# Hybrid layer of mLSTM, differential attention, memory cross-attention and feed-forward

A Trainium2 kernel in Tile, and a series of changes to it. Each change is traced through the code, then its result is given.

The kernel splits fp32 operands into high and low float32r parts and forms most products from three matmuls (`mm3`), accumulating in PSUM tiles of the tags `acc` and `sm`. Projection work is written as generators on the queue of `Weave`. The attention loop pumps that queue between its own steps, and short callbacks are deferred by `W.later`. Intermediate results such as `g_d`, `rq_d`, `oT_d` and `kv_d` go through DRAM tiles and are loaded again later. Tile derives the semaphores and the slot releases from the recorded accesses, while the tensor engine keeps the order in which the code is traced.

## The inputs

The reference program's inputs, by name, type and shape:

~~~text
x: float32 [1, 1024, 1024]
mem: float32 [1, 256, 1024]
positions: int32 [1, 1024]
w_in: float32 [1, 1024, 8200]
b_in: float32 [1, 8200]
conv_w: float32 [1, 4, 1024]
conv_b: float32 [1, 1024]
ml_norm_w: float32 [1, 1024]
lam_q1: float32 [1, 64]
lam_k1: float32 [1, 64]
lam_q2: float32 [1, 64]
lam_k2: float32 [1, 64]
da_norm_w: float32 [1, 1024]
w_proj_a: float32 [1, 1024, 1024]
w_proj_b: float32 [1, 1024, 1024]
w_mix_out: float32 [1, 1024, 1024]
ln1_g: float32 [1, 1024]
ln1_b: float32 [1, 1024]
w_xq: float32 [1, 1024, 1024]
w_xk: float32 [1, 1024, 1024]
w_xv: float32 [1, 1024, 1024]
w_xo: float32 [1, 1024, 1024]
ln2_g: float32 [1, 1024]
ln2_b: float32 [1, 1024]
w_ffn_gate: float32 [1, 1024, 2816]
w_ffn_up: float32 [1, 1024, 2816]
w_ffn_down: float32 [1, 2816, 1024]
ln3_g: float32 [1, 1024]
ln3_b: float32 [1, 1024]
~~~

## The kernel

This version passes the check below. Parts that the changes do not touch are left out, as marked.

~~~python
import heapq
import math
from collections import deque
from contextlib import ExitStack
import numpy as np
import concourse.bass as bass
import concourse.tile as tile
from concourse import mybir
from concourse._compat import with_exitstack
F = mybir.dt.float32
R = mybir.dt.float32r
I32 = mybir.dt.int32
AF = mybir.ActivationFunctionType
OP = mybir.AluOpType
AX = mybir.AxisListType
PSUM = bass.MemoryType.PSUM
DRAM = bass.MemoryType.DRAM
T = 1024
D = 1024
KT = 8
FT = 22
NQ = FT // 2
PLAN_L = (("s", "v"), None)
ALPHA = 2.0 ** 0.25
LAM_INIT = 0.8 - 0.6 * math.exp(-0.3 * 0)
EPS = 1e-5
BIG = 1e30
NEG = -1e30
AHEAD = 200
X_AT = (3, 4, 6, 7, 9, 10, 12, 13)
NROPE = 4
NRAW = 4
AHEAD_T = 80
NG_A = 5
FILL_0 = ("P0", "V0", "G0")
FILL = (("P1", "P2", "G0"), ("V2", "P3", "q1", "G0"), ("P4", "q2", "q3", "G0", "G0"), ("V4", "P5", "q0", "G0"),
        ("P6", "G0", "G0", "G0"), ("V6", "P7", "G0"), ("G0", "h0", "h1", "h2", "h3", "v0", "v1", "v2", "v3", "Y0", "Y4"), ())
QUANTA = {"P": 32, "V": 32, "G": 16, "q": 8, "v": 8, "h": 0, "Y": 16}
PUMPS = 60
QUANTA_7 = 60
PUMP_S = 1
PUMP_T = 2
PUMP_O = 2
LAG_O = 5
LAG_ST = 8
LAG_LN = 24
NT = 6
CUT = 640
LAG_B = (25, 25)
LAG_B0 = 30
AHEAD_U = 150
LN2_POOL = (0, 1)
HALVES = (slice(0, 512), slice(512, 1024))
LAG_SM = 14
AHEAD_S = 100
class Weave:
    def __init__(self):
        self.queue = deque()
        self.cur = None
        self.done = set()
        self.t = 0
        self.due = []
        self.n = 0
    def add(self, name, gen):
        self.queue.append((name, gen))
    def later(self, quanta, fn):
        heapq.heappush(self.due, (self.t + quanta, self.n, fn))
        self.n += 1
    def step(self):
        if self.cur is None:
            if not self.queue:
                return False
# ... lines 73 to 82 left out
    def pump(self, n):
        end = self.t + n
        while self.t < end and self.step():
            pass
    def ensure(self, name):
        while name not in self.done:
            assert self.step()
    def drain(self):
        while self.step():
            pass
    def flush(self):
        while self.due:
            heapq.heappop(self.due)[2]()
def bcast(ap, n):
    return bass.AP(tensor=ap.tensor, offset=ap.offset, ap=[[0, 128], [1, n]])
@with_exitstack
def hybrid_layer(ctx: ExitStack, tc: tile.TileContext, a: dict, out: bass.AP):
    nc = tc.nc
    V, S, G, PE = nc.vector, nc.scalar, nc.gpsimd, nc.tensor
    dma = nc.sync.dma_start
    cst = ctx.enter_context(tc.tile_pool(name="cst", bufs=1))
    wp = ctx.enter_context(tc.tile_pool(name="wp", bufs=3))
    xp = ctx.enter_context(tc.tile_pool(name="xp", bufs=4))
    ps = ctx.enter_context(tc.tile_pool(name="ps", bufs=4, space=PSUM))
    dr = ctx.enter_context(tc.tile_pool(name="dr", bufs=1, space=DRAM))
    ctx.enter_context(tc.manual_schedule(engines={mybir.EngineType.PE}))
    W = Weave()
    turn = {"h": 0, "l": 0, "plan": None}
    hi_plan = ["s", "g"]
    lo_plan = ["v", "v", "v", "g"]
    def to_hi(dst, src, eng=None):
        if eng is None:
            eng = hi_plan[turn["h"] % len(hi_plan)]
            turn["h"] += 1
        if eng == "s":
            S.activation(dst, src, AF.Copy)
        elif eng == "g":
            G.tensor_scalar(dst, src, 1.0, 0.0, op0=OP.mult, op1=OP.add)
        else:
            V.tensor_copy(dst, src)
    def to_lo(dst, src, hi, eng=None):
        if eng is None:
            eng = lo_plan[turn["l"] % len(lo_plan)]
            turn["l"] += 1
        (V if eng == "v" else G).tensor_tensor(dst, src, hi.bitcast(F), op=OP.subtract)
    def mm(o, l, r, start=False, stop=False):
        PE.matmul(o, l, r, start=start, stop=stop, skip_group_check=True)
    def mm3(o, l, r, start=False, stop=False):
        mm(o, l[0], r[0], start=start)
        mm(o, l[0], r[1])
        mm(o, l[1], r[0], stop=stop)
    def load_w(src, pool=None):
        with tc.high_priority(offset=AHEAD):
            raw = (pool or wp).tile([128, 1024], F, tag="wraw", name="wraw", bufs=NRAW if pool else 3)
            n = int(np.prod(src.shape[1:]))
            dst = raw[:, :n]
            if len(src.shape) == 3:
                dst = dst.rearrange("p (k c) -> p k c", k=src.shape[1])
            dma(dst, src)
        return raw
    def split_w(src, pool=None):
        n = src.shape[-1]
        eh, el = turn["plan"] or (None, None)
        hi = (pool or wp).tile([128, 512], R, tag="whi", name="whi", bufs=6 if pool else 4)
        lo = (pool or wp).tile([128, 512], R, tag="wlo", name="wlo", bufs=6 if pool else 4)
        with tc.high_priority(offset=AHEAD):
            to_hi(hi[:, :n], src, eh)
            to_lo(lo[:, :n], src, hi[:, :n], el)
        return hi, lo
    def split_all(src, n=1024, pool=None):
        return [split_w(src[:, s:min(s + 512, n)], pool) for s in range(0, n, 512)]
    def cut(pair, c0, c1):
        return pair[0][:, c0:c1], pair[1][:, c0:c1]
    def acc_tile(name="acc"):
        return ps.tile([128, 512], F, tag="acc", name=name, bufs=3)
    def sm_tile(name="sm"):
        return ps.tile([128, 512], F, tag="sm", name=name, bufs=5)
    def g_fm(wsrc, acts, evac, pool=None, w=None):
        w = w or split_all(load_w(wsrc, pool), 1024, pool)
        for j, (ah, al) in enumerate(acts):
            n = ah.shape[-1]
            acc = acc_tile()
            for k in range(KT):
                mm3(acc[:, :n], cut(w[k // 4], (k % 4) * 128, (k % 4) * 128 + 128), (ah[:, k, :], al[:, k, :]),
                    k == 0, k == KT - 1)
                yield
            evac(j, acc)
# ... lines 170 to 184 left out
    def big4(pool, tag, bufs):
        return [(pool.tile([128, 8, 512], R, tag=tag, name="bh", bufs=bufs),
                 pool.tile([128, 8, 512], R, tag=tag, name="bl", bufs=bufs)) for _ in range(2)]
    def load_slab(dst, k, src, pool=None):
        raw = load_w(src, pool)
        for h in range(2):
            hs = slice(h * 512, (h + 1) * 512)
            to_hi(dst[h][0][:, k, :], raw[:, hs])
            to_lo(dst[h][1][:, k, :], raw[:, hs], dst[h][0][:, k, :])
    def both(acts):
        return [(acts[u // 2], (u % 2) * 256) for u in range(4)]
    def half(act):
        return [(act, 0), (act, 256)]
    kv_d = dr.tile([2, 2, 8, 128, 256], F, name="kv_d")
    qk_d = dr.tile([4, 128, 8, 256], F, name="qk_d")
    vo_d = dr.tile([4, 128, 8, 256], F, name="vo_d")
    hT_d = dr.tile([2, 8, 128, 1024], F, name="hT_d")
    oT_d = dr.tile([8, 128, 1024], F, name="oT_d")
    g_d = dr.tile([16, 128, 1024], F, name="g_d")
    rq_d = dr.tile([8, 2, 2, 128, 1024], F, name="rq_d")
    row_d = dr.tile([2, 32, 128], F, name="row_d")
    dec_d = dr.tile([1, 32], F, name="dec_d")
    xT = big4(xp, "big", 4)
    with tc.tile_pool(name="mp", bufs=1, reuse_waits="tile") as mp:
        memr = mp.tile([128, 8, 256], F, name="memr")
        mem = (mp.tile([128, 8, 256], R, name="memh"), mp.tile([128, 8, 256], R, name="meml"))
        def g_kv(i, f):
            def ev(j, acc):
                e = mp.tile([128, 2, 256], R, tag="ev", name="ev", bufs=6)
                to_hi(e[:, 0, :], acc[:, :256], "s")
                to_lo(e[:, 1, :], acc[:, :256], e[:, 0, :], "v")
                dma(kv_d[i, :, f].rearrange("a p c -> p a c"), e.bitcast(F))
            yield from g_fm(a["wxk" if i == 0 else "wxv"][f], [mem], ev, pool=mp, w=first if i + f == 0 else None)
        def g_x(k):
            load_slab(xT, k, a["xT"][:, k, :])
            yield from ()
# ... lines 221 to 226 left out
        with tc.high_priority(offset=AHEAD):
            w0 = mp.tile([128, 1024], F, tag="wraw", name="wraw", bufs=NRAW)
# ... lines 229 to 243 left out
    ident = cst.tile([128, 128], F, name="ident")
    dma(ident, a["c_ident"])
    mhalf = cst.tile([128, 8], F, name="mhalf")
    V.memset(mhalf, -0.5)
    epsc = cst.tile([128, 1], F, name="epsc")
    V.memset(epsc, EPS)
    bfm = cst.tile([128, 48], F, name="bfm")
    dma(bfm, a["b_fm"])
    ngate = cst.tile([128, 16], F, name="ngate")
    V.tensor_scalar(ngate, bfm[:, 32:48], -1.0, None, op0=OP.mult)
    dag = cst.tile([128, 8], F, name="dag")
    dma(dag, a["dag"])
    V.tensor_scalar(dag, dag, 1.0 - LAM_INIT, None, op0=OP.mult)
    invf = cst.tile([128, 2], F, name="invf")
    dma(invf, a["c_inv"])
    pio2 = cst.tile([128, 1], F, name="pio2")
    V.memset(pio2, math.pi / 2)
    nlam = cst.tile([128, 1], F, name="nlam")
    with tc.tile_pool(name="lt", bufs=1, reuse_waits="tile") as lt:
        lamv = lt.tile([128, 4, 64], F, name="lamv")
        dma(lamv, bass.AP(tensor=a["lam"].tensor, offset=a["lam"].offset, ap=[[0, 128], [64, 4], [1, 64]]))
        lsum = lt.tile([128, 2], F, name="lsum")
        lprod = lt.tile([128, 64], F, name="lprod")
# ... lines 267 to 269 left out
        lexp = lt.tile([128, 2], F, name="lexp")
# ... lines 271 to 274 left out
    rp = rope_stack.enter_context(tc.tile_pool(name="rp", bufs=1, side="right", reuse_waits="tile"))
    cmask = rp.tile([128, 512], F, name="cmask")
    dma(cmask, a["c_cmask"])
    ones = rp.tile([128, 128], R, name="ones")
    V.tensor_scalar(ones, cmask[:, 0:128], 1.0, 1.0 / 128, op0=OP.mult, op1=OP.add)
    cosT = rp.tile([128, 1024], F, tag="tab", name="cosT", bufs=2)
    sinT = rp.tile([128, 1024], F, tag="tab", name="sinT", bufs=2)
    res = {}
    with tc.tile_pool(name="ap", bufs=1, reuse_waits="tile") as A:
        ltbig = A.tile([128, 128], F, name="ltbig")
        dma(ltbig, a["c_ltbig"])
        bhalf = A.tile([128, 48], F, name="bhalf")
        V.tensor_scalar(bhalf, bfm, 0.5, None, op0=OP.mult)
        cw = A.tile([128, 32], F, name="cw")
        dma(cw, a["cw"])
        cb = A.tile([128, 8], F, name="cb")
        dma(cb, a["cb"])
        mlg = A.tile([128, 8], F, name="mlg")
        dma(mlg, a["mlg"])
        gtok = A.tile([128, 8, 8], F, name="gtok")
        bif = A.tile([32, 2], F, name="bif")
        dma(bif, a["b_if"])
        bv = A.tile([128, 1024], F, name="bv")
        dma(bv, bcast(a["b_v"], 1024))
        def g_proj_qk(h, which):
            t_ = which * 4 + h
            pad = A.tile([128, 1027], F, tag="pad", name="pad", bufs=2)
            V.memset(pad[:, 0:3], 0.0)
            def ev(j, acc):
                S.activation(pad[:, 3 + j * 512:3 + (j + 1) * 512], acc, AF.Identity, bias=bfm[:, t_:t_ + 1])
            yield from g_fm(a["wfm"][t_], xT, ev)
            y = A.tile([128, 1024], F, tag="y", name="y", bufs=4)
            V.tensor_scalar(y, pad[:, 0:1024], cw[:, t_ * 4:t_ * 4 + 1], cb[:, t_:t_ + 1], op0=OP.mult, op1=OP.add)
            for j in range(1, 4):
                V.scalar_tensor_tensor(y, pad[:, j:j + 1024], cw[:, t_ * 4 + j:t_ * 4 + j + 1], y,
                                       op0=OP.mult, op1=OP.add)
            sc = 0.5 * (128 ** -0.5 if which == 0 else 1.0)
            for j in range(2):
                th = A.tile([128, 512], F, tag="th", name="th", bufs=2)
                yj = y[:, j * 512:(j + 1) * 512]
                S.activation(th, yj, AF.Tanh, scale=0.5)
                G.tensor_scalar(th, th, sc, sc, op0=OP.mult, op1=OP.add)
                V.tensor_tensor(yj, yj, th, op=OP.mult)
            res["qk"[which], h] = y
        def g_first():
            v = A.tile([128, 8, 257], F, tag="v", name="v", bufs=2)
            G.memset(v[:, :, 256:257], 1.0)
            acc = [acc_tile() for _ in range(3)] + [sm_tile() for _ in range(5)]
            for k in range(KT):
                if k % 3 == 0:
                    raw = load_w(a["wv0"][:, k:min(k + 3, KT), :])
                w = split_w(raw[:, (k % 3) * 264:(k % 3) * 264 + 264])
                for i in range(8):
                    xh, xl = xT[i // 4]
                    c = slice((i % 4) * 128, (i % 4) * 128 + 128)
                    mm3(acc[i][:, :264], (xh[:, k, c], xl[:, k, c]), cut(w, 0, 264), k == 0, k == KT - 1)
                    if i % 2 == 1:
                        yield
            for i in range(8):
                V.tensor_tensor(v[:, i, 0:256], acc[i][:, :256], bv[:, 0:256], op=OP.add)
                S.activation(gtok[:, :, i], acc[i][:, 256:264], AF.Copy)
            res["v", 0] = v
        def g_proj_v(h):
            v = A.tile([128, 8, 257], F, tag="v", name="v", bufs=2)
            G.memset(v[:, :, 256:257], 1.0)
            def ev(u, acc):
                V.tensor_tensor(v[:, 2 * u:2 * u + 2, 0:256], acc.rearrange("p (i c) -> p i c", i=2),
                                bv[:, None, h * 256:(h + 1) * 256].to_broadcast([128, 2, 256]), op=OP.add)
            yield from g_tm(a["wvt"][h], KT, both(xT), ev)
            res["v", h] = v
        def g_proj_o(h, d):
            t_ = 8 + h * 2 + d
            og = A.tile([128, 1024], F, tag="og", name="og", bufs=3)
            def ev(j, acc):
                res["act2"] = S.activation(og[:, j * 512:(j + 1) * 512], acc, AF.Tanh, scale=0.5,
                                           bias=bhalf[:, t_:t_ + 1]).ins
            yield from g_fm(a["wfm"][t_], xT, ev)
            G.tensor_scalar(og, og, 0.5, 0.5, op0=OP.mult, op1=OP.add)
            res["o", h, d] = og
        def g_gate(i, pool, tag, bufs):
            def ev(j, acc):
                gt = pool.tile([128, 512], F, tag=tag, name="gt", bufs=bufs)
                if i < NG_A:
                    res["act2"] = S.activation(gt, acc, AF.Tanh, scale=0.5, bias=bhalf[:, 32 + i:33 + i]).ins
                elif i < 8:
                    S.activation(gt, acc, AF.Exp, scale=-1.0, bias=ngate[:, i:i + 1])
                else:
                    S.activation(gt, acc, AF.Identity, bias=bfm[:, 32 + i:33 + i])
                S.dma_start(g_d[i][:, j * 512:(j + 1) * 512], gt)
            yield from g_fm(a["wfm"][32 + i], xT, ev)
        def mlstm(h):
            q, k, v = res["q", h], res["k", h], res["v", h]
            Mb = A.tile([128, 8, 128], F, tag="Mb", name="Mb")
            dma(Mb.rearrange("p c t -> p (c t)"), bcast(row_d[0, h * 8:h * 8 + 8], 1024))
            wib = A.tile([128, 1024], F, tag="wib", name="wib")
# ... lines 370 to 372 left out
            kw = A.tile([128, 8, 128], F, tag="kw", name="kw")
            hn = A.tile([128, 8, 257], F, tag="hn", name="hn")
            pT = []
            for g in range(2):
# ... lines 377 to 380 left out
                for c in range(4):
                    cc = 4 * g + c
                    S.activation(kw[:, cc, :], tp[:, c * 128:(c + 1) * 128], AF.Copy,
                                 scale=tok[:, 32 + h * 8 + cc:33 + h * 8 + cc])
                yield 2
                sp = sm_tile("sp")
                wT = A.tile([128, 512], F, tag="wT", name="wT", bufs=2)
                for c in range(4):
                    cc = 4 * g + c
                    cs = slice(c * 128, (c + 1) * 128)
                    mm(sp[:, cs], k[:, cc * 128:(cc + 1) * 128], q[:, cc * 128:(cc + 1) * 128], c == 0, True)
                    res["act"] = S.activation(wT[:, cs], Mb[:, cc, :], AF.Exp, scale=-1.0,
                                              bias=tok[:, h * 8 + cc:h * 8 + cc + 1]).ins
                pt = A.tile([128, 512], F, tag="pT", name="pT", bufs=2)
                V.tensor_tensor(pt, sp, wT, op=OP.mult)
                pT.append(pt)
                yield 3
            C = [None]
            for cc in range(8):
                if cc < 7:
                    kv = sm_tile("kv")
                    mm(kv[:, :257], kw[:, cc, :], v[:, cc, :], True, True)
                    Cn = A.tile([128, 257], F, tag="C", name="C", bufs=3)
# ... lines 404 to 409 left out
                    yield 2
                nm = sm_tile("nm")
                mm(nm[:, :257], pT[cc // 4][:, (cc % 4) * 128:(cc % 4) * 128 + 128], v[:, cc, :], True, cc == 0)
                if cc > 0:
                    mm(nm[:, :257], wib[:, cc * 128:(cc + 1) * 128], C[cc], stop=True)
                S.activation(hn[:, cc, :], nm[:, :257], AF.Copy)
                yield 3
            st = A.tile([128, 8, 6], F, tag="st", name="st", bufs=2)
            mv = A.tile([128, 8, 2], F, tag="mv", name="mv", bufs=2)
# ... lines 419 to 422 left out
            rd = A.tile([128, 8], F, tag="rd", name="rd", bufs=2)
            V.scalar_tensor_tensor(rd, hn[:, :, 256], -1.0, hn[:, :, 256], op0=OP.mult, op1=OP.max)
            V.tensor_tensor(rd, rd, tok[:, 64 + h * 8:72 + h * 8], op=OP.max)
            V.reciprocal(rd, rd)
            rs = A.tile([128, 8], F, tag="rs", name="rs", bufs=2)
# ... lines 428 to 436 left out
            for d in range(2):
                for g in range(2):
# ... lines 439 to 441 left out
                    hs = A.tile([128, 512], F, tag="wT", name="hs", bufs=2)
                    hp = A.tile([128, 2, 512], R, tag="hst", name="hp", bufs=2)
# ... lines 444 to 449 left out
        def addA(h):
            W.add(f"v{h}", g_proj_v(h) if h else g_first())
            W.add(f"q{h}", g_proj_qk(h, 0))
            W.add(f"k{h}", g_proj_qk(h, 1))
            for d in range(2):
                W.add(f"o{h}{d}", g_proj_o(h, d))
        addA(0)
        W.ensure("v0")
        posi = A.tile([128, 1024], I32, tag="y", name="posi", bufs=4)
        dma(posi, bcast(a["pos"], 1024))
        ang = A.tile([128, 1024], F, tag="y", name="ang", bufs=4)
        V.tensor_copy(ang, posi)
        V.tensor_scalar(ang, ang, invf[:, 0:1], None, op0=OP.mult)
        nq = A.tile([128, 1024], F, tag="y", name="nq", bufs=4)
        MAGIC = 12582912.0
# ... lines 465 to 474 left out
        gall = A.tile([32, 12, 128], F, tag="hn", name="gall")
# ... lines 476 to 479 left out
        for j, g_ in enumerate((gi, gf)):
            PE.transpose(tp[:32, j * 128:(j + 1) * 128], gtok[:, 4 * j:4 * j + 4, :].rearrange("p h c -> p (h c)"), ident)
            S.activation(g_, tp[:32, j * 128:(j + 1) * 128], AF.Identity, bias=bif[:, j:j + 1])
        rowi = A.tile([4, 1024], F, tag="hst", name="rowi", bufs=2)
        dma(rowi.rearrange("h (c t) -> h c t", c=8), gi)
        gy = gall[:, 2, :]
        V.scalar_tensor_tensor(gy, gf, -1.0, gf, op0=OP.mult, op1=OP.max)
        S.activation(gy, gy, AF.Exp, scale=-1.0)
        S.activation(gy, gy, AF.Ln, bias=1.0)
        glf = gall[:, 3, :]
        V.scalar_tensor_tensor(glf, gf, 0.0, gy, op0=OP.min, op1=OP.subtract)
        rowlf = A.tile([4, 1024], F, tag="y", name="rowlf", bufs=4)
        dma(rowlf.rearrange("h (c t) -> h c t", c=8), glf)
        mext = A.tile([4, 1152], F, name="mext", tag="v", bufs=2)
        V.memset(mext[:, 127:128], 0.0)
        V.tensor_tensor_scan(mext[:, 128:], rowlf, rowi, 0.0, op0=OP.add, op1=OP.max)
        gm = gall[:, 4, :]
        dma(gm, mext[:, 128:].rearrange("h (c t) -> h c t", c=8))
        gmp = A.tile([32, 1], F, name="gmp")
# ... lines 499 to 507 left out
        gwi = gall[:, 9, :]
        S.activation(gwi, gM, AF.Exp, scale=-1.0, bias=gmp)
        gnl = A.tile([32, 1], F, name="gnl")
        V.tensor_scalar(gnl, gM[:, 127:128], -1.0, None, op0=OP.mult)
        gws = gall[:, 10, :]
        S.activation(gws, gu, AF.Exp, bias=gnl)
        gem = gall[:, 11, :]
        S.activation(gem, gm, AF.Exp, scale=-1.0)
        dma(row_d[0], gM)
        dma(row_d[1], gwi)
        dma(dec_d.rearrange("o c -> (o c)")[:, None], gwi[:, 127:128])
        decb = A.tile([128, 32], F, name="decb")
        dma(decb, bass.AP(tensor=dec_d.tensor, offset=dec_d.offset, ap=[[0, 128], [1, 32]]))
        tok = A.tile([128, 96], F, name="tok")
        W.drain()
# ... lines 523 to 536 left out
    with tc.tile_pool(name="bp", bufs=1, reuse_waits="tile") as B:
        def g_rope(h, which):
            t_ = 16 + 8 * which + h
            def ev(j, acc):
                js = slice(j * 512, (j + 1) * 512)
                raw = B.tile([128, 512], F, tag="rope", name="raw", bufs=NROPE)
                rot = B.tile([128, 512], F, tag="rope", name="rot", bufs=NROPE)
                S.activation(raw, acc, AF.Identity, bias=bfm[:, t_:t_ + 1])
                V.stream_shuffle(rot, raw, [i ^ 16 for i in range(32)])
                V.tensor_tensor(raw, raw, cosT[:, js], op=OP.mult)
                G.tensor_tensor(rot, rot, sinT[:, js], op=OP.mult)
                V.tensor_tensor(raw, raw, rot, op=OP.add)
                to_hi(rot.bitcast(R), raw, "s")
                S.dma_start(rq_d[h, which, 0][:, js], rot)
                V.tensor_tensor(raw.bitcast(R), raw, rot, op=OP.subtract)
                dma(rq_d[h, which, 1][:, js], raw)
            yield from g_fm(a["wfm"][t_], xT, ev)
        def load_qk(h):
            t = [[B.tile([128, 1024], R, tag=f"{n}{c}", name=f"{n}{c}") for c in range(2)] for n in ("Q", "K", "klo")]
            for c0, c1 in ((0, 256), (256, 512), (512, 1024)):
                for n in range(3):
                    for c in range(2):
                        src = rq_d[h, min(n, 1), max(n - 1, 0), c * 64:c * 64 + 64, c0:c1]
                        both_ = bass.AP(tensor=src.tensor, offset=src.offset,
                                        ap=[[128 * 1024 if n == 0 else 0, 2], [1024, 64], [1, c1 - c0]])
                        dma(t[n][c][:, c0:c1].bitcast(F), both_)
            return t
        def g_vB(pr):
            bvd = B.tile([128, 256], F, tag="bvd", name="bvd", bufs=1)
            dma(bvd, bcast(a["b_v"][1024 + pr * 256:1280 + pr * 256], 256))
            vh = [B.tile([128, 8, 128], R, tag="vh", name="vh", bufs=3) for _ in range(2)]
            vl = [B.tile([128, 8, 128], R, tag="vl", name="vl", bufs=3) for _ in range(2)]
            def ev(u, acc):
                vt = B.tile([128, 2, 256], F, tag="rope", name="vt", bufs=NROPE)
                V.tensor_tensor(vt, acc.rearrange("p (i c) -> p i c", i=2),
                                bvd[:, None, :].to_broadcast([128, 2, 256]), op=OP.add)
                for j in range(2):
                    s_ = vt[:, :, j * 128:(j + 1) * 128]
                    to_hi(vh[j][:, 2 * u:2 * u + 2, :], s_, "s")
                    to_lo(vl[j][:, 2 * u:2 * u + 2, :], s_, vh[j][:, 2 * u:2 * u + 2, :], "v")
            yield from g_tm(a["wvt"][4 + pr], KT, both(xT), ev)
            res["V", 2 * pr], res["V", 2 * pr + 1] = (vh[0], vl[0]), (vh[1], vl[1])
        def addB(h):
            W.add(f"Q{h}", g_rope(h, 0))
            W.add(f"K{h}", g_rope(h, 1))
        def scores(h, g, qk):
            out_ = []
            for i in (2 * g, 2 * g + 1):
# ... lines 585 to 588 left out
                e = [B.tile([128, 1024], F, tag=f"e{c}", name=f"e{c}", bufs=4 - 2 * c) for c in range(2)]
                mx = B.tile([128, 2], F, tag="mx", name="mx", bufs=3)
                su = B.tile([128, 2], F, tag="ssum", name="ssum", bufs=3)
                for c in range(2):
                    run = None
                    for j, (c0, c1) in enumerate(cuts):
                        w = c1 - c0
                        sp = sm_tile("sp")
                        qs = slice(i * 128, (i + 1) * 128)
                        mm(sp[:, :w], qk[0][c][:, qs], qk[1][c][:, c0:c1], start=True)
                        mm(sp[:, :w], qk[0][c][:, qs], qk[2][c][:, c0:c1], stop=True)
                        if j < len(cuts) - 1:
                            run = B.tile([128, 1], F, tag="run", name="run", bufs=2)
                            V.tensor_scalar(e[c][:, c0:c1], sp[:, :w], -0.125, None, op0=OP.mult, op1=OP.min,
                                            accum_out=run)
                        else:
                            V.tensor_tensor_reduce(e[c][:, c0:c1], sp[:, :w], cmask[:, 512 - w:512], scale=-0.125,
                                                   scalar=BIG if run is None else run, op0=OP.add, op1=OP.min,
                                                   accum_out=mx[:, c:c + 1])
                        yield PUMP_S
                for c in range(2):
                    S.activation(e[c][:, :n], e[c][:, :n], AF.Exp, scale=-1.0, bias=mx[:, c:c + 1],
                                 accum_out=su[:, c:c + 1])
                V.reciprocal(su, su)
                G.tensor_scalar(e[1][:, :n], e[1][:, :n], su[:, 1:2], nlam, op0=OP.mult, op1=OP.mult)
                V.scalar_tensor_tensor(e[0][:, :n], e[0][:, :n], su[:, 0:1], e[1][:, :n], op0=OP.mult, op1=OP.add)
                out_.append(e[0])
            res["a", h, g] = out_
        def values(h, g):
            ab = res.pop(("a", h, g))
            vv = res["V", h]
            op_ = sm_tile("op")
            pend = []
            def pv(kp, pair_):
                lastp = kp == g
                for kk in range(2):
                    kt = 2 * kp + kk
                    if lastp and kk == 1:
                        o, c0, c1 = op_[:, 128:256], 256, 384
                    else:
                        o, c0, c1 = op_[:, 0:256], kk * 256, kk * 256 + 256
                    mm3(o, (vv[0][:, kt, :], vv[1][:, kt, :]), cut(pair_, c0, c1), kt == 0, lastp and kk == 1)
            for kp in range(g + 1):
                tp = sm_tile("tp")
                w = 384 if kp == g else 512
                for kk in range(2):
                    kc = slice((2 * kp + kk) * 128, (2 * kp + kk + 1) * 128)
                    if kp == g and kk == 1:
                        PE.transpose(tp[:, 256:384], ab[1][:, kc], ident)
# ... lines 638 to 640 left out
                th_ = B.tile([128, 512], R, tag="ath", name="ath", bufs=3)
                tl_ = B.tile([128, 512], R, tag="atl", name="atl", bufs=2)
                with tc.high_priority(offset=AHEAD_T):
                    to_hi(th_[:, :w], tp[:, :w], "s")
                    to_lo(tl_[:, :w], tp[:, :w], th_[:, :w], "v")
# ... lines 646 to 652 left out
            sq = B.tile([128, 256], F, tag="sq", name="sq", bufs=2)
            S.activation(sq, op_[:, :256], AF.Square)
            sqp = [B.tile([128, 256], R, tag=f"sq{j}", name="sqp") for j in range(2)]
            to_hi(sqp[0], sq, "g")
            to_lo(sqp[1], sq, sqp[0], "v")
            of = B.tile([128, 256], F, tag="of", name="of", bufs=1)
            S.activation(of, op_[:, :256], AF.Copy, scale=dag[:, h:h + 1])
            def norm():
                ss = sm_tile("ss")
                mm(ss[:, :256], ones, sqp[0], start=True)
                mm(ss[:, :256], ones, sqp[1], stop=True)
                rt = B.tile([128, 256], F, tag="sq", name="rt", bufs=2)
                S.activation(rt, ss[:, :256], AF.Ln, bias=epsc)
                S.activation(rt, rt, AF.Exp, scale=-0.5)
                G.tensor_tensor(of, of, rt, op=OP.mult)
                W.later(LAG_ST, lambda: dma(oT_d[h][:, g * 256:(g + 1) * 256], of))
            W.later(LAG_O, norm)
            yield PUMP_O
        def kv_pair(i, h):
            with tc.high_priority(offset=AHEAD):
                hi = B.tile([128, 512], R, tag="kvh", name="kvh", bufs=2)
                lo = B.tile([128, 512], R, tag="kvl", name="kvl", bufs=2)
                for j, t_ in enumerate((hi, lo)):
                    dma(t_.bitcast(F).rearrange("p (d c) -> p d c", d=2),
                        kv_d[i, j, 2 * h:2 * h + 2].rearrange("d p c -> p d c"))
            return hi, lo
        def spill(acc, dst):
            e = B.tile([128, 512], F, tag="rope", name="ev", bufs=NROPE)
            S.activation(e, acc, AF.Copy)
            S.dma_start(dst, e.rearrange("p (b c) -> p b c", b=2))
        def g_qk(h):
            kv = kv_pair(0, h)
            w = [split_all(load_w(a["wxqT"][2 * h + d])) for d in range(2)]
            for kp in range(4):
                acc = acc_tile()
                for i in range(2):
                    k = 2 * kp + i
                    for d in range(2):
                        mm3(acc[:, i * 256:(i + 1) * 256], cut(w[d][k // 4], (k % 4) * 128, (k % 4) * 128 + 128),
                            cut(kv, d * 256, d * 256 + 256), i == 0 and d == 0, d == 1)
                    yield
                spill(acc, qk_d[h][:, 2 * kp:2 * kp + 2, :])
        def g_vo(h):
            kv = kv_pair(1, h)
            w = [split_all(load_w(a["wxo"][2 * h + d])) for d in range(2)]
            for cb in range(2):
                for kt in range(2):
                    acc = acc_tile()
                    for d in range(2):
                        mm3(acc, cut(kv, d * 256 + kt * 128, d * 256 + kt * 128 + 128), w[d][cb], d == 0, d == 1)
                        yield
                    spill(acc, vo_d[2 * cb:2 * cb + 2, :, 2 * h + kt, :].rearrange("b p c -> p b c"))
        gates = iter(range(NG_A, 16))
        def attention():
# ... lines 707 to 722 left out
            yield from values(*late)
        def g_load(part):
            if part == 0:
                res["hT"] = big4(xp, "big", 4)
            hT = res["hT"]
            ks = slice(2 * part, 2 * part + 2)
            for h in range(2):
                for i in range(2):
                    dma(hT[h][i][:, ks, :].bitcast(F),
                        hT_d[i, ks, :, h * 512:(h + 1) * 512].rearrange("k p c -> p k c"))
            yield from ()
        def add_ya(fs):
            for f in fs:
                W.add(f"ya{f}", g_ya(f))
        def gate(i, pool, tag):
            gt = pool.tile([128, 1024], F, tag=tag, name="gt", bufs=2)
            dma(gt, g_d[i])
            if NG_A <= i < 8:
                S.activation(gt, gt, AF.Ln, bias=1.0)
                S.activation(gt, gt, AF.Exp, scale=-1.0)
                return gt
            if i >= 8:
                S.activation(gt, gt, AF.Tanh, scale=0.5)
            G.tensor_scalar(gt, gt, 0.5, 0.5, op0=OP.mult, op1=OP.add)
            return gt
        def g_ya(f):
            gt = gate(f, rp, "tab")
            def ev(j, acc):
                V.tensor_tensor(gt[:, j * 512:(j + 1) * 512], acc, gt[:, j * 512:(j + 1) * 512], op=OP.mult)
            yield from g_fm(a["wpa"][f], res["hT"], ev)
            dma(g_d[f], gt)
        def add_fill(nm, h):
            if nm[0] == "G":
                W.add("g", g_gate(next(gates), B, "rope", NROPE))
            elif nm[0] == "P":
                addB(h)
            elif nm[0] == "V":
                W.add(nm, g_vB(h // 2))
            elif nm[0] == "h":
                W.add("hT", g_load(h))
            elif nm[0] == "Y":
                add_ya(range(h, h + 4))
            elif nm[0] == "q":
                W.add("q", g_qk(h))
            else:
                W.add("v", g_vo(h))
        for nm in FILL_0:
            add_fill(nm, int(nm[1]))
        W.drain()
        steps, share, left = attention(), 0.0, 0.0
        h = 0
        for nm in FILL[0]:
            add_fill(nm, int(nm[1]))
        share = sum(QUANTA[nm[0]] for nm in FILL[0]) / PUMPS
        for n in steps:
            if n is None:
                h += 1
                for nm in FILL[h] if h < 8 else ():
                    add_fill(nm, int(nm[1]))
                share = sum(QUANTA[nm[0]] for nm in FILL[h]) / PUMPS if h < 7 else QUANTA_7 / PUMPS
                continue
            left += n * share
            W.pump(int(left))
            left -= int(left)
        W.pump(LAG_O)
        W.flush()
    with tc.tile_pool(name="mrg", bufs=1, reuse_waits="tile") as Mg:
        oT = big4(Mg, "oT", 4)
        for k in range(KT):
            load_slab(oT, k, oT_d[k], Mg)
        W.drain()
        rope_stack.close()
        def g_yb(f, mix):
            gt = gate(8 + f, Mg, "gt")
            ma = Mg.tile([128, 1024], F, tag="ma", name="ma", bufs=2)
            dma(ma, g_d[f])
            def ev(j, acc):
                js = slice(j * 512, (j + 1) * 512)
                V.tensor_tensor(gt[:, js], acc, gt[:, js], op=OP.mult)
                V.tensor_tensor(gt[:, js], gt[:, js], ma[:, js], op=OP.add)
                to_hi(mix[j][0][:, f, :], gt[:, js], "s")
                to_lo(mix[j][1][:, f, :], gt[:, js], mix[j][0][:, f, :], "v")
            yield from g_fm(a["wpb"][f], oT, ev)
        mix = big4(xp, "big", 4)
# ... lines 807 to 809 left out
    zp = ctx.enter_context(tc.tile_pool(name="zp", bufs=1, reuse_waits="tile"))
    z = [zp.tile([128, 1024], F, name=f"z{i}") for i in range(8)]
    for i in range(8):
        dma(z[i], a["x"][i * 128:(i + 1) * 128, :])
    X = ctx.enter_context(tc.tile_pool(name="xq", bufs=1, side="right", reuse_waits="tile"))
    def temp(name):
        return X.tile([128, 512], F, tag="t", name=name, bufs=NT)
    l_stack = ExitStack()
    L = l_stack.enter_context(tc.tile_pool(name="lp", bufs=1, reuse_waits="tile"))
    def ln_rows(n):
        g_ = L.tile([128, 1024], F, tag="lng", name="lng", bufs=1)
        b_ = L.tile([128, 1024], F, tag="lnb", name="lnb", bufs=1)
        dma(g_, bcast(a["ln"][2 * n], 1024))
        dma(b_, bcast(a["ln"][2 * n + 1], 1024))
        return g_, b_
    def small(n, w):
        return zp.tile([128, w], F, tag=n, name=n, bufs=3)
    def rsqrt(var):
        rs = small("lrs", 1)
        with tc.high_priority(offset=AHEAD_U):
            G.tensor_tensor(rs, var, mhalf[:, 0:1], op=OP.pow)
        return rs
    def norm_mul(zt, mu, gb, cols, dst=None):
        for js in cols:
            V.scalar_tensor_tensor((dst if dst is not None else zt)[:, js], zt[:, js], mu, gb[0][:, js], op0=OP.subtract, op1=OP.mult)
    def norm_add(zt, rs, gb, cols):
        for js in cols:
            V.scalar_tensor_tensor(zt[:, js], zt[:, js], rs, gb[1][:, js], op0=OP.mult, op1=OP.add)
    def layer_norm(zt, gb, pool=False):
        st = zp.tile([128, 2, 6], F, tag="lst", name="lst", bufs=2)
# ... lines 840 to 848 left out
        if pool:
            js = HALVES[1]
            G.tensor_scalar(zt[:, js], zt[:, js], rs, 0.0, op0=OP.mult, op1=OP.add)
            G.tensor_tensor(zt[:, js], zt[:, js], gb[1][:, js], op=OP.add)
    def to_feature(i, dst):
        zt = z[i]
        c = slice((i % 4) * 128, (i % 4) * 128 + 128)
        for g in range(2):
            tp = sm_tile("tp")
            for k in range(4):
                PE.transpose(tp[:, k * 128:(k + 1) * 128], zt[:, (4 * g + k) * 128:(4 * g + k + 1) * 128], ident)
            t3 = tp.rearrange("p (k c) -> p k c", k=4)
            to_hi(dst[0][:, 4 * g:4 * g + 4, c], t3, "s")
            to_lo(dst[1][:, 4 * g:4 * g + 4, c], t3, dst[0][:, 4 * g:4 * g + 4, c], "v")
    def pair(pool, tag, name, bufs):
        return (pool.tile([128, 8, 512], R, tag=tag, name=name + "h", bufs=bufs),
                pool.tile([128, 8, 512], R, tag=tag, name=name + "l", bufs=bufs))
    def g_add(wsrc, act, h, b, gb, dst=None):
        def ev(u, acc):
            for i in range(2):
# ... lines 869 to 887 left out
    def g_sc(hh, h, x_, dst):
        def ev(u, acc):
            with tc.high_priority(offset=AHEAD_S):
                mx = zp.tile([128, 2], F, tag="xmx", name="xmx", bufs=4)
# ... lines 892 to 894 left out
                su = zp.tile([128, 2], F, tag="xsu", name="xsu", bufs=4)
# ... lines 896 to 921 left out
    def blocks(pool):
        r = []
        for i in range(2):
            big = xp.tile([128, 8, 512], R, tag="big", name="xb", bufs=4).rearrange("p a b -> p (a b)")
            big = big.rearrange("p (n k c) -> p n k c", n=4, k=4)
            ext = pool.tile([128, 3, 4, 256], R, tag=f"ext{i}", name="xe")
            r.append([big[:, n] for n in range(4)] + [ext[:, n] for n in range(3)])
        return r
    x2 = [blocks(X), None]
    def tt(dst, x_, y_, op):
        V.tensor_tensor(dst, x_, y_, op=op)
    def put(h, n, c, src, elo):
        if len(src.shape) == 2:
            src = src.rearrange("p (k c) -> p k c", k=4)
        to_hi(x2[h][0][n][:, :, c], src, "s")
        to_lo(x2[h][1][n][:, :, c], src, x2[h][0][n][:, :, c], elo)
    def diff_tile():
        return X.tile([128, 512], F, tag="d", name="d", bufs=2).rearrange("p (k c) -> p k c", k=4)
# ... lines 940 to 970 left out
    def block_sums(p, late):
        c = slice(p * 128, p * 128 + 128)
        def part(n, i):
            return x2[1][i][n][:, :, c].bitcast(F)
        t, u = diff_tile(), diff_tile()
# ... lines 976 to 992 left out
    def g_sums(late):
        for p in range(2):
            block_sums(p, late)
        yield from ()
# ... lines 997 to 1004 left out
    Fp = ctx.enter_context(tc.tile_pool(name="fp", bufs=1, reuse_waits="tile"))
    x2[1] = blocks(Fp)
    hid = (Fp.tile([128, 2, 1024], R, name="hidh"), Fp.tile([128, 2, 1024], R, name="hidl"))
    hid2 = [[x_[0].rearrange("p k c -> p (k c)").rearrange("p (f c) -> p f c", f=2) for x_ in x2[h]]
            for h in range(2)]
    def g_seven(wsrc, q, halves, evac):
        raw = [load_w(wsrc[2 * q + i]) for i in range(2)]
        a11, a12, a21, a22 = (r[:, s:s + 512] for r in raw for s in (0, 512))
        with tc.high_priority(offset=AHEAD):
            s1 = X.tile([128, 512], F, tag="s1", name="s1")
# ... lines 1015 to 1026 left out
        def prod(bank, b, start=False, stop=False):
            for k in range(4):
                for i, h in enumerate(halves):
                    mm3(bank[:, i * 256:(i + 1) * 256], cut(w[b], k * 128, k * 128 + 128),
                        (x2[h][0][b][:, k, :], x2[h][1][b][:, k, :]), start and k + i == 0, stop and k == 3)
                if k % 2 == 1 or len(halves) == 2:
                    yield
# ... lines 1034 to 1103 left out
    def down_w(q):
        raw = [load_w(a["wd"][2 * q + f]) for f in range(2)]
        return [[split_w(raw[f][:, b * 512:(b + 1) * 512]) for f in range(2)] for b in range(2)]
    def down(w, i, b):
        acc = acc_tile()
        c = slice(i * 128, i * 128 + 128)
        for f in range(2):
            mm3(acc, (hid[0][:, f, c], hid[1][:, f, c]), w[b][f], f == 0, f == 1)
            yield
        return acc
    def g_down(q):
        w = down_w(q)
        for b in range(2):
            for i in range(8):
                acc = yield from down(w, i, b)
                zs = z[i][:, b * 512:(b + 1) * 512]
                V.scalar_tensor_tensor(zs, zs, ALPHA if q == 0 else 1.0, acc, op0=OP.mult, op1=OP.add)
# ... lines 1121 to 1138 left out
    def down4(w, i, b, acc, fs):
        c = slice(i * 128, i * 128 + 128)
        c2 = slice(i % 4 * 128, i % 4 * 128 + 128)
        for f in fs:
            l = [x_[:, f, c] for x_ in hid] if f < 2 else [x_[:, f - 2, c2] for x_ in hid2[i // 4]]
            mm3(acc, l, w[b][f], f == 0, f == 3)
            yield
    def g_last():
        w = last_w()
        gb = X.tile([128, 2, 1024], F, tag="ext0", name="ln3")
        for j in range(2):
            dma(gb[:, j, :], bcast(a["ln"][4 + j], 1024))
        junk = X.tile([128, 3, 1024], F, tag="ext1", name="junk")
# ... lines 1152 to 1205 left out
def fm_blocks(w):
    k, n = w.shape
    return np.ascontiguousarray(w.reshape(k // 128, 128, n // 128, 128).transpose(2, 1, 0, 3))
def tm_blocks(w, c):
    k, n = w.shape
    return np.ascontiguousarray(w.reshape(k // 128, 128, n // c, c).transpose(2, 1, 0, 3))
def cols(v):
    return np.ascontiguousarray(v.reshape(-1, 128).T)
def rotary_order():
    p = np.arange(64)
    q, r = p // 32, p % 32
    one = np.where(r < 16, 16 * q + r, 32 + 16 * q + r - 16)
    return (64 * np.arange(32)[:, None] + one[None, :]).reshape(-1)
# ... lines 1219 to 1261 left out
def kernel(**inputs):
# ... lines 1263 to 1267 left out
    for name, arr in lay_out(inputs).items():
        arrays[f"in_{name}_dram"] = arr
        aps[name] = nc.dram_tensor(f"in_{name}_dram", arr.shape, mybir.dt.from_np(arr.dtype),
                                   kind="ExternalInput").ap()
    out = nc.dram_tensor("out_0_dram", (T, D), F, kind="ExternalOutput").ap()
# ... lines 1273 to 1277 left out
~~~

## The check

Each version is built for the chip and then run in the instruction-level simulator with its race detector on. The run must end, and the outputs must be finite and agree with the reference within bounds. A version can fail by a data race (a PSUM bank conflict among them), a semaphore race, a deadlock, NaN or inf, wrong values, a read of memory that it has not written, or a refusal by the build. The simulator fills memory that was never written with NaN and refuses most reads of bytes that still belong to an earlier tile. Tile gives a tile its slot at its first write; tiles of one tag take their slots in the order in which the code first writes them, while other ready work may be reordered; a deadlock over slots is found when the kernel is built.

## Change 1, to the kernel above

~~~diff
--- before.py
+++ after.py
@@ -360,7 +360,7 @@
                     S.activation(gt, acc, AF.Exp, scale=-1.0, bias=ngate[:, i:i + 1])
                 else:
                     S.activation(gt, acc, AF.Identity, bias=bfm[:, 32 + i:33 + i])
-                S.dma_start(g_d[i][:, j * 512:(j + 1) * 512], gt)
+                dma(g_d[i][:, j * 512:(j + 1) * 512], gt)
             yield from g_fm(a["wfm"][32 + i], xT, ev)
         def mlstm(h):
             q, k, v = res["q", h], res["k", h], res["v", h]
~~~

The change issues the store of each `gt` tile into `g_d[i]` in `g_gate` from the sync queue instead of the scalar engine's queue. Two things are to be checked: whether each `gt` slot stays held until its store has read it, and whether the store's wait for the activation on `nc.sync` cannot close a cycle with the loads queued around it.

`ev` in `g_gate` makes a new `gt` for each half `j`: one `S.activation` branch writes it and the store reads it. In the attention phase the tile takes one of the `NROPE` = 4 slots of tag `"rope"`. Tile releases a slot after all recorded accessors, and the store is one on either queue, so the slot's next writer waits for it. `gate` reads the row back from the tracked tile `g_d`. The Trainium skill's page "DMA: Bandwidth & Descriptors" says that a completion semaphore, not a shared queue, orders two DMAs, and Tile emits that wait.

On `nc.sync` the store waits for its activation, which needs 8 × 3 = 24 matmuls into `acc` and a free slot. Their weights come from the `load_w` at the top of `g_fm`, and in the attention phase the slot's former holder was last used in an earlier `ev` or `spill`. All of that is traced before the store, so no later load is among its predecessors. A load raised by `tc.high_priority(offset=AHEAD)` is placed only after what it depends on, so one ahead of the store does not need it. The wait closes no circle.

Verdict: it passes the check.

Result: the version passed the check.

## Change 2, to the kernel above

~~~diff
--- before.py
+++ after.py
@@ -665,7 +665,7 @@
                 S.activation(rt, ss[:, :256], AF.Ln, bias=epsc)
                 S.activation(rt, rt, AF.Exp, scale=-0.5)
                 G.tensor_tensor(of, of, rt, op=OP.mult)
-                W.later(LAG_ST, lambda: dma(oT_d[h][:, g * 256:(g + 1) * 256], of))
+                dma(oT_d[h][:, g * 256:(g + 1) * 256], of)
             W.later(LAG_O, norm)
             yield PUMP_O
         def kv_pair(i, h):
~~~

The change issues the store of `of` into `oT_d` directly inside `norm` instead of deferring it by `LAG_ST` quanta through `W.later`. Two things are to be checked: whether every use of `of` is traced before the next `values` call first writes its single slot, and whether every `oT_d` store comes before the `load_slab` reads that fill `oT`.

Each `of` has three accessors: the `S.activation` in `values`, the `G.tensor_tensor` in `norm`, and the store. `norm` stays due `LAG_O` = 5 quanta after `values` queues it, and the store moves from 5 + 8 = 13 quanta to the statement after the multiply. Callbacks do not advance `W.t`, so the next `values` call stays where it was, and the slot's last use only moves earlier. Tile's release of the one slot counts the store, so the next `S.activation` into `of` waits for it. The store needs only the multiply, which needs `rt` and `ss`; none of these reads the next `of`, so the wait is not circular. `h`, `g` and `of` belong to that one call.

`norm` now traces its store itself. After the loop stand `W.pump(LAG_O)` and `W.flush()`, and `flush` pops callbacks until `self.due` is empty. Every queued `norm`, and with it every 256-column store, is therefore traced before `load_slab(oT, k, oT_d[k], Mg)`. The loads find these stores as recorded writers of `oT_d` and wait for their completion.

Verdict: it passes the check.

Result: the version passed the check.

## Change 3, to the kernel above

~~~diff
--- before.py
+++ after.py
@@ -33,7 +33,7 @@
 AHEAD_T = 80
 NG_A = 5
 FILL_0 = ("P0", "V0", "G0")
-FILL = (("P1", "P2", "G0"), ("V2", "P3", "q1", "G0"), ("P4", "q2", "q3", "G0", "G0"), ("V4", "P5", "q0", "G0"),
+FILL = (("P1", "P2", "G0"), ("V2", "P3", "q1", "G0"), ("P4", "q2", "q3", "G0", "G0"), ("V4", "P5", "q0"),
         ("P6", "G0", "G0", "G0"), ("V6", "P7", "G0"), ("G0", "h0", "h1", "h2", "h3", "v0", "v1", "v2", "v3", "Y0", "Y4"), ())
 QUANTA = {"P": 32, "V": 32, "G": 16, "q": 8, "v": 8, "h": 0, "Y": 16}
 PUMPS = 60
~~~

The change removes one `G0` entry from the fourth group of `FILL`, which also lowers that group's pump share. Two things are to be checked: whether the generators needed by later heads, such as `V4` and `P5`, are complete when attention uses their results, and whether every row of `g_d` that `gate` loads has been written by a `g_gate`.

The fourth group's `G0` stood last, behind `V4`, `P5` and `q0`, so those three are added in the same order as in the kernel above. Its `g_fm` yields 8 times for each of two halves, which is the 16 that `QUANTA` gives it. Work and share fall together, from 88 to 72 quanta over `PUMPS` = 60. `values` takes `res["V", h]` from a dictionary that `g_vB` fills as its last act, so a missing `V4` would stop the trace and could not feed bad numbers.

`gates = iter(range(NG_A, 16))` holds rows 5 to 15, eleven values, and each `G0` makes one `next(gates)`. `FILL_0` has one `G0`, and the groups of `FILL` now have 1, 1, 2, 0, 3, 1, 1 and 0. Ten draws hand out rows 5 to 14, so no `g_gate` stores row 15.

`g_yb` calls `gate(8 + f, Mg, "gt")` and fills slice `f` of the eight in `mix`. At `f` = 7, `dma(gt, g_d[i])` loads row 15, whose 128 × 1024 elements were never written and hold NaN. With no writer recorded, there is nothing to wait for.

Verdict: it produces NaN or inf.

Result: the version produced NaN or inf.

~~~text
NonfiniteError: g_d_76 has 131072 nan elements, 100%
~~~
